# A change to a kernel

A Trainium2 kernel in raw Bass. Each change is traced through the code before it is run; then its result is given, and at the end why.

## The inputs

From the reference program:

~~~python
D_MODEL = 1024
BATCH = 1
SEQ = 2048
DEPTH = 1
N_MIXERS = 4
BLOCK = 128
EPS = 1e-6
SB_HEADS = 16
SB_HEAD_DIM = D_MODEL // SB_HEADS
SB_WIDTH = SB_HEADS * SB_HEAD_DIM
GM_WIDTH = 2 * D_MODEL
GM_CHUNK = 128
GM_GROUPS = 16
CV_WIDTH = 2 * D_MODEL
CV_KERNEL = 31
FX_HEADS = 16
FX_HEAD_DIM = D_MODEL // FX_HEADS
FX_WIDTH = FX_HEADS * FX_HEAD_DIM
kernel_name = "hybrid_sb_gmlp_conv_fox_trunk"
_drawn_inputs = setup_inputs
def setup_inputs(seed: int = 0) -> dict:
    key = jax.random.key(seed)
    ks = iter(jax.random.split(key, 32))
    nA, nB, nC, nD = _layer_counts()
    f32 = jnp.float32
    def nrm(shape, scale):
        return jax.random.normal(next(ks), shape, f32) * scale
    def gain(n, width):
        return 1.0 + nrm((n, width), 0.02)
    d_in = D_MODEL ** -0.5
    return {
        "x": nrm((BATCH, SEQ, D_MODEL), 1.0),
        "a_norm": gain(nA, D_MODEL),
        "a_w_in": nrm((nA, D_MODEL, 4 * SB_WIDTH), d_in),
        "a_w_out": nrm((nA, SB_WIDTH, D_MODEL), SB_WIDTH ** -0.5),
        "b_norm": gain(nB, D_MODEL),
        "b_w_in": nrm((nB, D_MODEL, 3 * GM_WIDTH), d_in),
        "b_v_ln_g": gain(nB, GM_WIDTH),
        "b_v_ln_b": nrm((nB, GM_WIDTH), 0.02),
        "b_w_s": nrm((nB, GM_GROUPS, GM_CHUNK, GM_CHUNK), GM_CHUNK ** -0.5),
        "b_b_s": 1.0 + nrm((nB, GM_GROUPS, GM_CHUNK), 0.1),
        "b_w_out": nrm((nB, GM_WIDTH, D_MODEL), GM_WIDTH ** -0.5),
        "c_norm": gain(nC, D_MODEL),
        "c_w_in": nrm((nC, D_MODEL, 3 * CV_WIDTH), d_in),
        "c_conv_w": nrm((nC, CV_KERNEL, CV_WIDTH), CV_KERNEL ** -0.5),
        "c_conv_b": nrm((nC, CV_WIDTH), 0.02),
        "c_ln_g": gain(nC, CV_WIDTH),
        "c_ln_b": nrm((nC, CV_WIDTH), 0.02),
        "c_w_out": nrm((nC, CV_WIDTH, D_MODEL), CV_WIDTH ** -0.5),
        "d_norm": gain(nD, D_MODEL),
        "d_w_in": nrm((nD, D_MODEL, 4 * FX_WIDTH + FX_HEADS), d_in),
        "d_b_f": 3.0 + nrm((nD, FX_HEADS), 0.5),
        "d_w_out": nrm((nD, FX_WIDTH, D_MODEL), FX_WIDTH ** -0.5),
        "final_norm": 1.0 + nrm((D_MODEL,), 0.02),
    }
def setup_inputs(seed=0):
    import zlib
    import numpy as np
    out = dict(_drawn_inputs(seed))
    spreads = {}
    factors = {'a_norm': 4.658, 'final_norm': 2.825}
    for name, (base, spread) in spreads.items():
        noise = np.random.default_rng([zlib.crc32(name.encode()), seed]).standard_normal(out[name].shape)
        drawn = base * np.exp(spread * noise) if base else spread * noise
        out[name] = __import__('jax').numpy.asarray(drawn.astype(out[name].dtype))
    for name, factor in factors.items():
        out[name] = (out[name] * factor).astype(out[name].dtype)
    return out
~~~

## The kernel

This version passes the check below. Parts that the changes do not touch are left out, as marked.

~~~python
import concourse.bass as bass
from concourse import mybir
from contextlib import ExitStack
F32 = mybir.dt.float32
F32R = mybir.dt.float32r
BF16 = mybir.dt.bfloat16
ALU = mybir.AluOpType
ACT = mybir.ActivationFunctionType
P = 128
S = 2048
D = 1024
H = 16
DH = D // H
KT = D // P
NB = S // P
CH = 512
NC = S // CH
CB = CH // P
EPS = 1e-6
Z_SCALE = DH ** -0.5
HD = D // 2
HH = H // 2
GB = 2
GT = GB * P
SCRATCH = 1024
KB = 1024
AT_IDENT = SCRATCH + 128
AT_HT_HI = AT_IDENT + 512
AT_HT_LO = AT_HT_HI + 64 * KB
BASE = AT_HT_LO + 64 * KB
AT_W = [(BASE + 8 * KB * b, BASE + 8 * KB * b + 4 * KB) for b in range(2)]
AT_Y = BASE + 16 * KB
AT_Q = [BASE + 86 * KB, BASE + 92 * KB]
AT_U = BASE + 32 * KB
AT_RT = BASE + 56 * KB
AT_DV = BASE + 72 * KB
AT_PAIR = BASE + 80 * KB
AT_OST = BASE + 82 * KB
AT_A = BASE + 84 * KB
AT_B = BASE + 85 * KB
AT_MASK = BASE + 88 * KB
AT_VT = BASE + 90 * KB
AT_SMALL = AT_VT + 512
AT_WV = [(BASE, BASE + 16 * KB), (BASE + 32 * KB, BASE + 48 * KB)]
AT_XT = [BASE + 64 * KB, BASE + 68 * KB, BASE + 72 * KB]
AT_XROW = [BASE + 76 * KB, BASE + 84 * KB]
AT_VST = BASE + 80 * KB
AT_JUNK = BASE + 92 * KB
AT_VFIRST = AT_U + 16 * KB
AT_WSTAGE = [(BASE + a * KB, BASE + b * KB) for a, b in ((16, 24), (20, 28), (84, 76))]
RW = len(AT_WSTAGE)
AT_WO_HI = AT_HT_HI
AT_WO_LO = AT_HT_LO
AT_SLOT = [(AT_HT_HI + 32 * KB, AT_HT_HI + 40 * KB, AT_HT_LO + 32 * KB),
           (AT_HT_HI + 48 * KB, AT_HT_HI + 56 * KB, AT_HT_LO + 48 * KB)]
AT_SLOT += [(BASE + at * KB, BASE + (at + 8) * KB, BASE + (at + 16) * KB) for at in (0, 24, 48)]
AT_XAGAIN = [AT_HT_LO + 40 * KB, AT_HT_LO + 44 * KB, BASE + 72 * KB, BASE + 76 * KB]
AT_NORM_ROW = AT_HT_LO + 56 * KB
AT_JUNK2 = AT_HT_LO + 60 * KB
AT_STAT2 = AT_HT_LO + 62 * KB
def place(nc, name, shape, dt, offset):
    return nc.alloc_sbuf_tensor_at(name, shape, dt, offset=offset)
def as_f32(ap):
    return ap.bitcast(F32)
QPM = 3 * KT
LAST_G = KT - 2
def column_tiles():
    tiles = []
    for i in range(KT):
        tiles += [("k", i), ("q", i)]
        if i >= 2:
            tiles.append(("g", i - 2))
    return tiles + [("g", i) for i in range(LAST_G, KT)]
# ... lines 74 to 82 left out
    first, last = number["g", LAST_G], number["g", KT - 1]
    order += [(first, 2), (first, 0), (last, 2), (last, 0), (first, 1), (last, 1), (first, 3), (last, 3)]
    return [(t, 2 * c + f) for t, c in order for f in range(2)]
TILES = column_tiles()
GROUPS = projection_groups()
NT = len(TILES)
NG = len(GROUPS)
GROUP_OF = {(TILES[t][0], TILES[t][1], c // 2): g for g, (t, c) in enumerate(GROUPS)}
FIRST_G = [min(g for g, (t, _) in enumerate(GROUPS) if t == n) for n in range(NT)]
FINAL_G = [max(g for g, (t, _) in enumerate(GROUPS) if t == n) for n in range(NT)]
def high_stores(g):
    return sum(16 for t, _ in GROUPS[:g + 1] if TILES[t][0] != "g")
def low_stores(g):
    return 16 * (g + 1)
GATES_STORED = low_stores(NG - 1)
def column_tile_index(tile):
    kind, pair = tile
    return {"q": 0, "k": KT, "g": 2 * KT}[kind] + pair
STEPS = [(h, c, j, r) for h in range(H) for c in range(NC) for j in range(c, NC) for r in range(CB)]
HS = len(STEPS) // H
NS = len(STEPS)
PAIR = 2
NU = NS // CB
LEAD = 2
RU, RO = 3, 1
HALF = P // 2
GW = CH // 2
LEAD_SCORES = LEAD * CB
TURN_AFTER = 4
WARM = 9
BEFORE = 10
def groups_of_slots():
    slots, g, s = {}, BEFORE, -LEAD
    while g < NG:
        two = s < 0 or s % (HS // CB) == 0 or s % (4 * HS // CB) == 2 * HS // CB + 4
        slots[s] = list(range(g, min(g + (2 if two else 1), NG)))
        g, s = g + len(slots[s]), s + 1
    return slots
SLOT_GROUPS = groups_of_slots()
DONE = [-LEAD_SCORES - 1] * BEFORE + [CB * n + CB - 1 for n in sorted(SLOT_GROUPS) for _ in SLOT_GROUPS[n]]
LOAD_W = {DONE[FINAL_G[t - 2]] + 1: t for t in range(2, NT)}
HI_W = {n + 5: t for n, t in LOAD_W.items()}
PARTS = 4
WO_FROM = [DONE[GROUP_OF["g", KT - 1, c]] + 1 for c in range(2)]
WO_AT = {WO_FROM[k // (KT // 2)] + k % (KT // 2): k for k in range(KT)}
WO_HIGH_AT = {n + 6: k for n, k in WO_AT.items()}
def each_head(offsets):
    return {max(HS * h + at, -LEAD_SCORES): (h, j) for h in range(H) for j, at in enumerate(offsets) if h or j > 1}
PAIR_LOAD = each_head((-36, -24, -14, -2))
PAIR_DIF = each_head((-32, -20, -12, 0))
PAIR_HI = each_head((-28, -18, -6, 2))
PAIR_LO = each_head((-26, -16, -4, 4))
TG = S // GT
OUTM = GB * 2 * QPM
RG = len(AT_SLOT)
RX = len(AT_XAGAIN)
SHORT_FROM = DONE[GROUP_OF["g", KT - 1, 2]] + 1
LAST_K_FROM = NS - HS + 4 * CB + 3
REST_FROM = DONE[NG - 1] + 1
PIECE = 2
PIECES = KT // PIECE
PIECE_STEP = [SHORT_FROM + 8, SHORT_FROM + 11, SHORT_FROM + 14, LAST_K_FROM + 4] + [REST_FROM + at for at in (6, 7, 8, 10)]
LAST_PIECE_STEP = PIECE_STEP[-1] + 8
SUM_AT = {n: i for i, n in enumerate(PIECE_STEP)}
GATE_AT = {n + 4: i for i, n in enumerate(PIECE_STEP)}
HIGH_AT = {n + 8: i for i, n in enumerate(PIECE_STEP)}
OUT_SLOT = NU - 2
LAST_SLOT = LAST_PIECE_STEP // CB
def score_cols(m):
    _, c, j, r = STEPS[m]
    return r * P if j == c else 0
def sigma_block(m):
    _, c, j, r = STEPS[m]
    return CB - 1 - r if j == c else r
def turn_width(m):
    _, c, j, _ = STEPS[m]
    return (sigma_block(m) + 1) * P if j == c else CH
def chunk_end(u):
    h, c, j, _ = STEPS[CB * u]
    return NC * h + c if j == NC - 1 else None
def blocks_before(m):
    return turn_width(m - 1) // P if m % PAIR else 0
def blocks_of_pair(p):
    return (turn_width(PAIR * p) + turn_width(PAIR * p + 1)) // P
def inside(u):
    return 0 <= u < NU
CHAIN = 5
def rms_chain(nc, dve, chain, count, mean_sq, root, recip, tmp):
    def link(ins):
        nonlocal count
        ins.then_inc(chain, 1)
        count = count + 1
        dve.wait_ge(chain, count)
# ... lines 176 to 181 left out
def all_stages(nc, x, xT, a_norm, w_v, w_qkg, w_out, wo_low_parts, v_dram, qk_hi, qk_lo, g_dram, o_hi, o_lo,
                         final_norm, out):
    with ExitStack() as ctx:
        def sem(name):
            return ctx.enter_context(nc.semaphore(name))
        def sems(name, count):
            return [sem(f"{name}{n}") for n in range(count)]
# ... lines 189 to 216 left out
        u_t = [[place(nc, f"u{n}_{r}", [P, CH], F32, AT_U + 2 * KB * (CB * n + r)) for r in range(CB)] for n in range(RU)]
# ... lines 218 to 238 left out
        def pb(name):
            return ctx.enter_context(nc.psum_tensor(name, [P, CH], F32))
        z_ps = [pb(f"z_ps{n}") for n in range(3)]
        turn_ps = [ctx.enter_context(nc.psum_tensor(f"turn_ps{n}", [P, 2, CH], F32)) for n in range(2)]
        t_ps = [turn_ps[n // 2][:, n % 2, :] for n in range(4)]
        o_ps = pb("o_ps")
        p_ps = z_ps[1:]
# ... lines 246 to 287 left out
        s_plo = sem("made_lo_ready")
        s_k = sems("k_chunk_loaded", NC)
        s_q = sems("q_chunk_loaded", 2)
        s_const = sem("constants_ready")
        s_z = sem("scores_ready")
        s_u = sem("u_ready")
# ... lines 294 to 336 left out
        LAST = NB - 1
        LAST_PARTS = [slice(0, CH), slice(CH, CH + CH // 2), slice(CH + CH // 2, D)]
        def block_of(s):
            return s // CB, slice((s % CB) * P, (s % CB + 1) * P)
        def piece_ks(i):
            k = i % PIECES * PIECE
            return slice(k, k + PIECE)
        def y_banks(n):
            return y_ps[max(n - 1, 0) % len(y_ps)]
        last_banks = y_banks(LAST) + [y_banks(LAST - 3)[0]]
        def half(f):
            return slice(f * KT // 2, (f + 1) * KT // 2)
        def quarter(q):
            return slice(2 * q, 2 * q + 2)
        def loads_of_xT(n):
            return n // 3 + (1 if n % 3 == 2 else 0)
        def v_stored(eng, v):
            eng.wait_ge(s_vout[v % 2], sum(32 if n % NB else 16 for n in range(v % 2, v + 1, 2)))
        def turned(p):
            return turn_ps[p % 2][:, :, 0:blocks_of_pair(p) * HALF].rearrange("p half (t n) -> p half t n", n=HALF)
        def by_halves(tile, p):
            return tile[:, 0:blocks_of_pair(p) * P].rearrange("p (t half n) -> p half t n", half=2, n=HALF)
        def bank_of(g):
            if g < BEFORE:
                return p_ps[g % 2]
            return p_ps[SLOT_GROUPS[DONE[g] // CB].index(g)]
        def dv_free(eng, h, j):
            if h and j < NC - 1:
                eng.wait_ge(s_dvused, (NC - 1) * (h - 1) + j + 1)
            if h and j == NC - 1:
                eng.wait_ge(s_o, NC * h)
        with nc.Block() as block:
            @block.sync
            def _(sp):
                def load_x(s):
                    if s >= 2:
                        sp.wait_ge(s_sumsq, s - 1)
                    sp.dma_start(xrow[s % 2][:], x[s * P:(s + 1) * P, :]).then_inc(s_x[s % 2], 16)
                def load_xT(n):
                    if n >= 3:
                        sp.wait_ge(s_hlo, n - 2)
                    sp.dma_start(xt[n % 3][:], xT[n % NB]).then_inc(s_xT[n % 3], 16)
                def load_first(b, q):
                    sp.dma_start(xt[b][:, quarter(q), :], xT[b][:, quarter(q), :]).then_inc(s_xTq[b][q], 16)
                def load_wv_first(k):
                    sp.dma_start(wv_raw[0][:, k, :], w_v[0, :, k, :]).then_inc(s_wvraw[0][k], 16)
                def load_wv_second(q):
                    sp.dma_start(wv_raw[1][:, quarter(q), :], w_v[1, :, quarter(q), :]).then_inc(s_wvraw[1][q], 16)
                def load_pair(h, j):
                    d = NC * h + j
                    if d:
                        sp.wait_ge(s_dlo, d)
                    blocks = slice(j * CB, (j + 1) * CB)
                    sp.dma_start(va[:], v_dram[h, 0:P, blocks, :]).then_inc(s_va, 16)
                    sp.dma_start(vb[:], v_dram[h, 1:P + 1, blocks, :]).then_inc(s_va, 16)
                def load_w(t):
                    if t >= 2:
                        sp.wait_ge(s_p, FINAL_G[t - 2] + 1)
                    sp.dma_start(w_raw[t % 2][:], w_qkg[column_tile_index(TILES[t])]).then_inc(s_wraw[t % 2], 16)
                def load_out_weight(k):
                    if k == 0:
                        sp.wait_ge(s_sumsq, NB)
                    if k >= RW:
                        sp.wait_ge(s_wost[k % RW], 16 * (k // RW))
                    sp.dma_start(stage_raw[k % RW][:], w_out[k * P:(k + 1) * P, :]).then_inc(s_woraw[k % RW], 16)
                def store_out_weight(k):
                    rows = slice(k * P, (k + 1) * P)
                    sp.wait_ge(s_wolo, k + 1)
                    sp.dma_start(wo_low_parts[rows, :], as_f32(stage_lo[k % RW][:])).then_inc(s_wost[k % RW], 16)
                def out_weights_stored(k):
                    for n in range(RW):
                        sp.wait_ge(s_wost[n], 16 * len(range(n, k + 1, RW)))
                def load_k(h, j):
                    sp.wait_ge(s_ghi, high_stores(GROUP_OF["k", h // 2, j]))
                    sp.wait_ge(s_gst, low_stores(GROUP_OF["k", h // 2, j]))
                    if h:
                        sp.wait_ge(s_z, STEPS.index((h - 1, j, j, CB - 1)) + 1)
                    rows, cols = slice(D + h * DH, D + (h + 1) * DH), slice(j * CH, (j + 1) * CH)
                    for tile, src in ((k_hi, qk_hi), (k_lo, qk_lo)):
                        sp.dma_start(as_f32(tile[0:HALF, cols]), src[rows, cols]).then_inc(s_k[j], 16)
                        sp.dma_start(as_f32(tile[HALF:P, cols]), src[rows, cols]).then_inc(s_k[j], 16)
                def load_q(h, c):
                    sp.wait_ge(s_ghi, high_stores(GROUP_OF["q", h // 2, c]))
                    sp.wait_ge(s_gst, low_stores(GROUP_OF["q", h // 2, c]))
                    before = (h, c - 2) if c >= 2 else (h - 1, c + 2)
                    if before[0] >= 0:
                        sp.wait_ge(s_z, STEPS.index((*before, NC - 1, CB - 1)) + 1)
                    rows, cols = slice(h * DH, (h + 1) * DH), slice(c * CH, (c + 1) * CH)
                    for tile, src in ((q_hi, qk_hi), (q_lo, qk_lo)):
                        blocks = src[rows, cols].rearrange("p (i two t) -> p two i t", two=PAIR, t=P)
                        for odd in range(PAIR):
                            here = as_f32(tile[c % 2][odd * HALF:(odd + 1) * HALF, :]).rearrange("p (i t) -> p i t", t=P)
                            sp.dma_start(here, blocks[:, odd]).then_inc(s_q[c % 2], 16)
                def chunk_stored(c):
                    sp.wait_ge(s_oout[c % RO], 32 * ((NC * (H - 1) + c) // RO + 1))
                def load_group(t, k, loaded):
                    rows, cols = slice(k.start * P, k.stop * P), slice(t * GT, (t + 1) * GT)
                    for tile, src in ((oa, o_hi), (ob, o_lo), (gt, g_dram)):
                        sp.dma_start(tile[t % RG][:, k, :], src[rows, cols].rearrange("(k p) t -> p k t", p=P)).then_inc(loaded, 16)
                def load_xy(b):
                    if b >= RX:
                        sp.wait_ge(s_stored[b % RX], 16 * (b // RX))
                    sp.dma_start(xy[b % RX][:], x[b * P:(b + 1) * P, :]).then_inc(s_xy[b % RX], 16)
                load_wv_first(0)
                sp.dma_start(norm_col[:], a_norm).then_inc(s_norm, 16)
                load_first(0, 0)
                load_wv_first(1)
                load_first(1, 0)
                for q in range(1, KT // 2):
                    load_wv_first(2 * q)
                    load_first(0, q)
# ... lines 448 to 487 left out
                for n in range(-LEAD_SCORES, NS):
# ... lines 489 to 513 left out
                    if n in WO_AT:
# ... lines 515 to 517 left out
                        rows = slice(k * P, (k + 1) * P)
                        sp.dma_start(wo_raw[:, k, :], w_out[rows, :]).then_inc(s_woagain[k], 16)
                        sp.dma_start(as_f32(wo_lo[:, k, :]), wo_low_parts[rows, :]).then_inc(s_wolow, 16)
                    if n == SHORT_FROM:
                        sp.wait_ge(s_p, GROUP_OF["g", KT - 1, 2] + 1)
# ... lines 523 to 536 left out
                    if n == NS - 2:
                        sp.wait_ge(s_z, NS)
                        sp.wait_ge(s_gst, GATES_STORED)
                        chunk_stored(1)
                        load_group(2, slice(0, KT), s_in[2])
                    if n == NS - 1:
                        sp.wait_ge(s_t, NS // PAIR)
                        load_group(3, slice(0, KT), s_in[3])
                sp.wait_ge(s_o, H * NC)
# ... lines 546 to 563 left out
            def _(pool):
# ... lines 565 to 572 left out
                def weight_normed(t, ks):
                    if ks.start == 0:
                        pool.wait_ge(s_wraw[t % 2], 16 * (t // 2 + 1))
                    for k in ks:
                        last = nc.gpsimd.tensor_scalar(w_raw[t % 2][:, k, :], w_raw[t % 2][:, k, :], norm_col[:, k:k + 1], None, ALU.mult)
                    if ks.stop == KT:
                        last.then_inc(s_wnormed, 1)
                def weight_lo(t, ks):
                    if ks.start == 0:
                        pool.wait_ge(s_whi, t + 1)
                    for k in ks:
                        last = nc.gpsimd.tensor_tensor(w_lo[t % 2][:, k, :], w_raw[t % 2][:, k, :],
                                                       as_f32(w_hi[t % 2][:, k, :]), ALU.subtract)
                    if ks.stop == KT:
                        last.then_inc(s_wlo, 1)
                def dif(h, j):
                    d = NC * h + j
                    pool.wait_ge(s_va, 32 * (d + 1))
                    nc.gpsimd.tensor_tensor(va[:], vb[:], va[:], ALU.subtract).then_inc(s_dif, 1)
                def dv_low(h, j):
                    d = NC * h + j
                    pool.wait_ge(s_dhi, d + 1)
                    blocks = slice(j * CB, (j + 1) * CB)
                    nc.gpsimd.tensor_tensor(dv_head[:, blocks, DH:P], va[:], as_f32(dv_head[:, blocks, 0:DH]),
                                            ALU.subtract).then_inc(s_dlo, 1)
# ... lines 598 to 617 left out
            def _(pe):
                def turn_scale(s):
                    c, tok = block_of(s)
                    pe.wait_ge(s_chain, CHAIN * (s + 1))
                    nc.tensor.transpose(row_ps[c][:, tok], scale[:, s:s + 1].to_broadcast([P, P]), ident[:]).then_inc(s_row, 1)
                def products(v, ks):
                    f, (c, tok) = v // NB, block_of(v % NB)
                    for k in ks:
                        for n, (a, b) in enumerate(((hT_hi, wv_hi[f]), (hT_hi, wv_lo[f]), (hT_lo, wv_hi[f]))):
                            last = nc.tensor.matmul(v_ps[v % len(v_ps)][:], a[:, c, k, tok], b[:, k, :],
                                                    start=(k == 0 and n == 0), stop=(k == KT - 1 and n == 2))
                    return last
                pe.wait_ge(s_ident, 2)
                for _ in range(WARM):
                    nc.tensor.matmul(z_ps[0][:, 0:P], ident[:], ident[:], start=True, stop=True)
                for q in range(KT // 2):
                    for v in range(2):
                        if q == KT // 2 - 1:
                            pe.wait_ge(s_hlo, v + 1)
                        else:
                            pe.wait_ge(s_qlo, 2 * q + v + 1)
                        for k in range(2 * q, 2 * q + 2):
                            if v == 0:
                                pe.wait_ge(s_wvlo, k + 1)
                            last = products(v, [k])
                        if q == KT // 2 - 1:
                            last.then_inc(s_v, 1)
                for v in range(2, 2 * NB):
                    if v == 2:
# ... lines 647 to 653 left out
                    products(v, range(KT // 2))
                    if TURN_AFTER <= v < NB + TURN_AFTER:
                        turn_scale(v - TURN_AFTER)
                    if v == 2:
                        pe.wait_ge(s_hlo, v + 1)
                    products(v, range(KT // 2, KT)).then_inc(s_v, 1)
                def project(g):
                    t, c = GROUPS[g]
                    cols = slice(c % 2 * GW, (c % 2 + 1) * GW)
                    if g == FIRST_G[t]:
                        pe.wait_ge(s_wlo, t + 1)
                    if t < 2:
                        pe.wait_ge(s_hlo, NB + (c // 2 + 1) * CB)
                    for n in range(QPM):
                        k, (a, b) = n // 3, ((w_hi, hT_hi), (w_hi, hT_lo), (w_lo, hT_hi))[n % 3]
                        last = nc.tensor.matmul(bank_of(g)[:, 0:GW], a[t % 2][:, k, :], b[:, c // 2, k, cols],
                                                start=(n == 0), stop=(n == QPM - 1))
                    last.then_inc(s_p, 1)
                def scores(m, banks):
                    _, c, j, r = STEPS[m]
                    tau = slice(r // PAIR * P, (r // PAIR + 1) * P)
                    for n, (a, b) in enumerate(((q_hi, k_hi), (q_lo, k_hi), (q_hi, k_lo))):
                        for odd in range(PAIR):
                            rows = slice(odd * HALF, (odd + 1) * HALF)
                            lo = score_cols(m + odd)
                            sig = slice(j * CH + lo, (j + 1) * CH)
                            last = nc.tensor.matmul(banks[odd][:, 0:CH - lo], a[c % 2][rows, tau], b[rows, sig],
                                                    start=(n == 0), stop=(n == 2))
                            if n == 2:
                                last.then_inc(s_z, 1)
                def scores_first(u):
                    h, c, j, _ = STEPS[CB * u]
                    if c == 0:
                        pe.wait_ge(s_k[j], 64 * (h + 1))
                    if j == c:
                        pe.wait_ge(s_q[c % 2], 64 * (2 * h + c // 2 + 1))
                    if u:
                        pe.wait_ge(s_u, CB * u)
                    pe.wait_ge(s_plo, SLOT_GROUPS[u - LEAD - 1][0] + 1 if u else BEFORE)
                    scores(CB * u, z_ps[0:2])
                def scores_second(u):
                    pe.wait_ge(s_u, CB * u + 1)
                    if u:
                        pe.wait_ge(s_plo, SLOT_GROUPS[u - LEAD - 1][-1] + 1)
                    scores(CB * u + PAIR, (z_ps[2], z_ps[0]))
                def turns(p):
                    for m in range(PAIR * p, PAIR * p + PAIR):
                        _, c, j, _ = STEPS[m]
                        r = sigma_block(m)
                        for t in range(turn_width(m) // P):
                            lo = t * P if j == c else 0
                            at = (blocks_before(m) + t) * HALF
                            for half in range(2):
                                rows = slice(half * HALF, (half + 1) * HALF)
                                last = nc.tensor.transpose(turn_ps[p % 2][:, half, at:at + HALF],
                                                           u_t[m // CB % RU][t][rows, r * P - lo:(r + 1) * P - lo], ident[rows, rows])
                    last.then_inc(s_t, 1)
                def weigh(m):
                    h, c, j, r = STEPS[m]
                    w = turn_width(m)
                    if c == 0 and r == 0:
                        pe.wait_ge(s_dlo, NC * h + j + 1)
                    begin, end = j == c and r == 0, j == NC - 1 and r == CB - 1
                    if begin and NC * h + c:
                        pe.wait_ge(s_ost, NC * h + c)
                    p = m // PAIR
                    if m % PAIR == 0:
                        pe.wait_ge(s_lo, p + 1)
                    here = slice(blocks_before(m) * P, blocks_before(m) * P + w)
                    weights = dv_head[:, j * CB + sigma_block(m), :]
                    nc.tensor.matmul(o_ps[:, 0:w], weights, rt_hi[p % 2][:, here], start=begin, stop=False)
                    last = nc.tensor.matmul(o_ps[:, 0:w], weights, rt_lo[p % 2][:, here], start=False, stop=end)
                    if end:
                        last.then_inc(s_o, 1)
                    elif j == c and r == CB - 1:
                        last.then_inc(s_dvused, 1)
                def put_out(start, stop):
                    for i in range(start, stop):
                        t, half, m = i // OUTM, i // QPM, i % QPM
                        n, f, k = half // 2, half % 2, m // 3
                        if i == 0:
                            pe.wait_ge(s_woparts, KT)
                            pe.wait_ge(s_wolow, 16 * KT)
                            pe.wait_ge(s_plo, NG)
                            pe.wait_ge(s_u, NS)
                        if half == 0 and m % (3 * PIECE) == 0:
                            pe.wait_ge(s_plow, k // PIECE + 1)
                        if i == OUTM:
                            pe.wait_ge(s_plow, 2 * PIECES)
                        if t >= 2 and i % OUTM == 0:
                            pe.wait_ge(s_mlo, t - 1)
                        if m == 0 and n == 1:
                            pe.wait_ge(s_res, f + 1)
                        if m == 0 and n == len(y_ps):
                            pe.wait_ge(s_ost, H * NC)
                        if m == 0 and n >= len(y_ps) + 1:
                            pe.wait_ge(s_res, 2 * (n - len(y_ps)) + f + 1)
                        a, b = ((m_hi, wo_hi), (m_hi, wo_lo), (m_lo, wo_hi))[m % 3]
                        tok = slice(n % GB * P, (n % GB + 1) * P)
                        last = nc.tensor.matmul(y_banks(n)[f][:], a[t % RG][:, k, tok], b[:, k, f * CH:(f + 1) * CH],
                                                start=(m == 0), stop=(m == QPM - 1))
                        if m == QPM - 1:
                            last.then_inc(s_y, 1)
                for g in range(BEFORE):
                    if g < 2:
                        pe.wait_ge(s_vst, 2 * NB)
                    else:
                        pe.wait_ge(s_plo, g - 1)
                    project(g)
                pe.wait_ge(s_vfirst, 16)
                for k in range(KT):
                    last = nc.tensor.transpose(t_ps[3][:, k * NB:(k + 1) * NB], v_first[:, k * P:(k + 1) * P], ident[0:NB, 0:NB])
                last.then_inc(s_vturned, 1)
                for s in range(-LEAD, NU):
                    if inside(s + LEAD):
                        scores_first(s + LEAD)
                    if s == 0:
                        pe.wait_ge(s_vT, 1)
                    if inside(s):
                        pe.wait_ge(s_r, CB * s + CB)
                        turns(2 * s)
                        turns(2 * s + 1)
                    if inside(s + LEAD):
                        scores_second(s + LEAD)
                    for n, g in enumerate(SLOT_GROUPS.get(s, [])):
                        if inside(s + LEAD):
                            pe.wait_ge(s_u, CB * (s + LEAD) + 2 + n)
                        project(g)
                    if s >= OUT_SLOT:
                        put_out((s - OUT_SLOT) * QPM, (s - OUT_SLOT + 1) * QPM)
                    if inside(s):
                        for m in range(CB * s, CB * s + CB):
                            weigh(m)
                put_out((NU - OUT_SLOT) * QPM, TG * OUTM - QPM)
                pe.wait_ge(s_res, 2 * (LAST - 3) + 2)
                for cols, bank in zip(LAST_PARTS[1:], last_banks[1:]):
                    for k in range(KT):
                        for n, (a, b) in enumerate(((m_hi, wo_hi), (m_hi, wo_lo), (m_lo, wo_hi))):
                            last = nc.tensor.matmul(bank[:, 0:cols.stop - cols.start],
                                                    a[(TG - 1) % RG][:, k, (GB - 1) * P:GB * P], b[:, k, cols],
                                                    start=(k == 0 and n == 0), stop=(k == KT - 1 and n == 2))
                    last.then_inc(s_y, 1)
            @block.scalar
            def _(act):
                def square(s):
                    act.wait_ge(s_x[s % 2], 16 * (s // 2 + 1))
                    if s:
                        act.wait_ge(s_sumsq, s)
                    nc.scalar.activation(junk[:], xrow[s % 2][:], ACT.Square, accum_out=stat[:, s, 0:1]).then_inc(s_sumsq, 1)
                def root(s):
                    act.wait_ge(s_mean, s + 1)
                    nc.scalar.activation(stat[:, s, 2:3], stat[:, s, 1:2], ACT.Sqrt).then_inc(s_root, 1)
                def h_hi(n):
                    c, tok = block_of(n % NB)
                    if n < NB:
                        act.wait_ge(s_xT[n % 3], 16 * loads_of_xT(n))
                    else:
                        act.wait_ge(s_scaled, n - NB + 1)
                        act.wait_ge(s_v, n + 1)
                    nc.scalar.activation(hT_hi[:, c, :, tok], xt[n % 3][:], ACT.Copy).then_inc(s_hhi, 1)
                def first_hi(b, q):
                    c, tok = block_of(b)
                    act.wait_ge(s_xTq[b][q], 16)
                    nc.scalar.activation(hT_hi[:, c, quarter(q), tok], xt[b][:, quarter(q), :],
                                         ACT.Copy).then_inc(s_hhi if q == KT // 2 - 1 else s_qhi, 1)
                def third_hi(f):
                    c, tok = block_of(2)
                    act.wait_ge(s_xThalf if f == 0 else s_xT[2], 16)
                    nc.scalar.activation(hT_hi[:, c, half(f), tok], xt[2][:, half(f), :],
                                         ACT.Copy).then_inc(s_halfhi if f == 0 else s_hhi, 1)
                def wv_high(f, k):
                    act.wait_ge(s_wvraw[f][k if f == 0 else k // 2], 16)
                    nc.scalar.activation(wv_hi[f][:, k, :], wv_raw[f][:, k, :], ACT.Copy, scale=norm_col[:, k:k + 1]).then_inc(s_wvhi, 1)
                def empty_v(v):
# ... lines 828 to 834 left out
                    heads = slice(f * HH, (f + 1) * HH)
                    rows = vst[v % 2][:].rearrange("p (h n) -> p h n", h=HH)
                    act.dma_start(v_dram[heads, 0:P, t, :].rearrange("h p n -> p h n"), rows).then_inc(s_vout[v % 2], 16)
                    if t:
                        act.dma_start(v_dram[heads, P:P + 1, t - 1, :].rearrange("h p n -> p h n"), rows[0:1]).then_inc(s_vout[v % 2], 16)
                def dv_hi(h, j):
                    d = NC * h + j
                    act.wait_ge(s_dif, d + 1)
                    dv_free(act, h, j)
                    nc.scalar.activation(dv_head[:, j * CB:(j + 1) * CB, 0:DH], va[:], ACT.Copy).then_inc(s_dhi, 1)
                def weight_hi(t):
                    act.wait_ge(s_wnormed, t + 1)
                    nc.scalar.activation(w_hi[t % 2][:], w_raw[t % 2][:], ACT.Copy).then_inc(s_whi, 1)
                def made_high(g):
                    kind = TILES[GROUPS[g][0]][0]
                    act.wait_ge(s_p, g + 1)
                    if g:
                        act.wait_ge(s_plo, g)
                        act.wait_ge(s_ghi, high_stores(g - 1))
                    if kind == "g":
                        nc.scalar.activation(as_f32(made_hi[:]), bank_of(g)[:, 0:GW], ACT.Sigmoid).then_inc(s_phi, 1)
                    else:
                        nc.scalar.activation(made_hi[:], bank_of(g)[:, 0:GW], ACT.Copy).then_inc(s_phi, 1)
                def made_place(g):
                    t, c = GROUPS[g]
                    kind, pair = TILES[t]
                    row = pair * P + (D if kind == "k" else 0)
                    return kind, slice(row, row + P), slice(c * GW, (c + 1) * GW)
                def store_high(g):
                    kind, rows, cols = made_place(g)
                    if kind != "g":
                        act.wait_ge(s_phi, g + 1)
                        act.dma_start(qk_hi[rows, cols], as_f32(made_hi[:])).then_inc(s_ghi, 16)
                def store_low(g):
                    kind, rows, cols = made_place(g)
                    act.wait_ge(s_plo, g + 1)
                    act.dma_start((g_dram if kind == "g" else qk_lo)[rows, cols], as_f32(made_lo[:])).then_inc(s_gst, 16)
                def out_weight_hi(k):
                    act.wait_ge(s_woraw[k % RW], 16 * (k // RW + 1))
                    nc.scalar.activation(stage_hi[k % RW][:], stage_raw[k % RW][:], ACT.Copy).then_inc(s_wohi, 1)
                def out_weight_high(k):
                    act.wait_ge(s_woagain[k], 16)
                    nc.scalar.activation(wo_hi[:, k, :], wo_raw[:, k, :], ACT.Copy).then_inc(s_woparts, 1)
                def stick(m):
                    w = CH - score_cols(m)
                    r = m % CB
                    act.wait_ge(s_z, m + 1)
                    nc.scalar.activation(u_t[(m // CB) % RU][r][:, 0:w], z_ps[r % 3][:, 0:w],
                                         ACT.Sigmoid, scale=-Z_SCALE).then_inc(s_u, 1)
                def hi(p):
                    act.wait_ge(s_t, p + 1)
                    nc.scalar.activation(by_halves(rt_hi[p % 2][:], p), turned(p), ACT.Copy).then_inc(s_hi, 1)
                def empty(e):
                    act.wait_ge(s_o, e + 1)
                    if e >= RO:
                        act.wait_ge(s_oout[e % RO], 32 * (e // RO))
                    nc.scalar.activation(o_st[e % RO][:], o_ps[:], ACT.Copy).then_inc(s_ost, 1)
                def store_o(e):
                    h, c = e // NC, e % NC
                    rows, cols = slice(h * DH, (h + 1) * DH), slice(c * CH, (c + 1) * CH)
                    act.wait_ge(s_ost, e + 1)
                    act.dma_start(o_hi[rows, cols], o_st[e % RO][0:DH, :]).then_inc(s_oout[e % RO], 16)
                    act.dma_start(o_lo[rows, cols], o_st[e % RO][DH:P, :]).then_inc(s_oout[e % RO], 16)
                def piece_start(i):
                    t, k = i // PIECES, piece_ks(i)
                    act.wait_ge(s_psum, i + 1)
                    for j in range(k.start, k.stop):
                        for b in range(GB):
                            part = oa[t][:, j, b * P:(b + 1) * P]
                            first = t * GB + b
                            last = nc.scalar.activation(part, part, ACT.Identity, bias=vT[:, j, first:first + 1])
                    last.then_inc(s_pstart, 1)
                def piece_high(i):
                    t, k = i // PIECES, piece_ks(i)
                    act.wait_ge(s_pgated, i + 1)
                    nc.scalar.activation(m_hi[t][:, k, :], oa[t][:, k, :], ACT.Copy).then_inc(s_phigh, 1)
                def gated_high(t):
                    act.wait_ge(s_gated, t - 1)
                    nc.scalar.activation(m_hi[t % RG][:], oa[t % RG][:], ACT.Copy).then_inc(s_mhi, 1)
                def y_root(n):
                    act.wait_ge(s_ymean, n + 1)
                    nc.scalar.activation(stat2[:, n % RX, 2:3], stat2[:, n % RX, 1:2], ACT.Sqrt).then_inc(s_yroot, 1)
                def finish(n):
                    act.wait_ge(s_res, 2 * n + 2)
                    if n:
                        act.wait_ge(s_ysq, n)
                    nc.scalar.activation(junk2[:], xy[n % RX][:], ACT.Square, accum_out=stat2[:, n % RX, 0:1]).then_inc(s_ysq, 1)
                    y_root(n)
                    act.wait_ge(s_out, n + 1)
                    act.dma_start(out[n * P:(n + 1) * P, :], xy[n % RX][:]).then_inc(s_stored[n % RX], 16)
                def finish_last():
                    for f, cols in enumerate(LAST_PARTS):
                        act.wait_ge(s_res, 2 * LAST + f + 1)
                        act.wait_ge(s_ysq, LAST + f)
                        nc.scalar.activation(junk2[:, cols], xy[LAST % RX][:, cols], ACT.Square, scale=D ** -0.5,
                                             accum_out=last_sums[:, f:f + 1]).then_inc(s_ysq, 1)
                    y_root(LAST)
                    act.wait_ge(s_out, LAST + 1)
                    act.dma_start(out[LAST * P:(LAST + 1) * P, 0:CH], xy[(LAST + 1) % RX][:, 0:CH]).then_inc(s_stored[LAST % RX], 16)
# ... lines 934 to 1014 left out
            def _(dve):
                def mean(s):
                    dve.wait_ge(s_sumsq, s + 1)
                    nc.vector.tensor_scalar(stat[:, s, 1:2], stat[:, s, 0:1], 1.0 / D, EPS, ALU.mult, ALU.add).then_inc(s_mean, 1)
                def chain(s):
                    dve.wait_ge(s_root, s + 1)
                    rms_chain(nc, dve, s_chain, CHAIN * s, stat[:, s, 1:2], stat[:, s, 2:3], scale[:, s:s + 1], stat[:, s, 3:4])
                def scaled(s):
                    n = NB + s
                    c, tok = block_of(s)
                    dve.wait_ge(s_xT[n % 3], 16 * loads_of_xT(n))
                    dve.wait_ge(s_row, s + 1)
                    row = row_ps[c][:, tok].unsqueeze(1).to_broadcast([P, KT, P])
                    nc.vector.tensor_tensor(xt[n % 3][:], xt[n % 3][:], row, ALU.mult).then_inc(s_scaled, 1)
                def h_lo(n):
                    c, tok = block_of(n % NB)
                    dve.wait_ge(s_hhi, n + 1)
                    nc.vector.tensor_tensor(hT_lo[:, c, :, tok], xt[n % 3][:], as_f32(hT_hi[:, c, :, tok]),
                                            ALU.subtract).then_inc(s_hlo, 1)
                def first_lo(b, q):
                    c, tok = block_of(b)
                    last = q == KT // 2 - 1
                    dve.wait_ge(s_hhi if last else s_qhi, b + 1 if last else 2 * q + b + 1)
                    nc.vector.tensor_tensor(hT_lo[:, c, quarter(q), tok], xt[b][:, quarter(q), :],
                                            as_f32(hT_hi[:, c, quarter(q), tok]), ALU.subtract).then_inc(s_hlo if last else s_qlo, 1)
                def third_lo(f):
                    c, tok = block_of(2)
                    dve.wait_ge(s_halfhi if f == 0 else s_hhi, 1 if f == 0 else 3)
                    nc.vector.tensor_tensor(hT_lo[:, c, half(f), tok], xt[2][:, half(f), :], as_f32(hT_hi[:, c, half(f), tok]),
                                            ALU.subtract).then_inc(s_halflo if f == 0 else s_hlo, 1)
                def wv_low(f, k):
                    dve.wait_ge(s_wvhi, KT * f + k + 1)
                    nc.vector.scalar_tensor_tensor(wv_lo[f][:, k, :], wv_raw[f][:, k, :], norm_col[:, k:k + 1],
                                                   as_f32(wv_hi[f][:, k, :]), ALU.mult, ALU.subtract).then_inc(s_wvlo, 1)
                def out_weight_lo(k):
                    dve.wait_ge(s_wohi, k + 1)
                    nc.vector.tensor_tensor(stage_lo[k % RW][:], stage_raw[k % RW][:], as_f32(stage_hi[k % RW][:]),
                                            ALU.subtract).then_inc(s_wolo, 1)
                def made_low(g):
                    kind = TILES[GROUPS[g][0]][0]
                    dve.wait_ge(s_phi, g + 1)
                    if g:
                        dve.wait_ge(s_gst, low_stores(g - 1))
                    if kind == "g":
                        nc.vector.tensor_tensor(as_f32(made_lo[:]), bank_of(g)[:, 0:GW], as_f32(made_hi[:]), ALU.mult).then_inc(s_plo, 1)
                    else:
                        nc.vector.tensor_tensor(made_lo[:], bank_of(g)[:, 0:GW], as_f32(made_hi[:]), ALU.subtract).then_inc(s_plo, 1)
                def scan(m):
                    _, c, j, r = STEPS[m]
                    u = u_t[(m // CB) % RU][r][:, 0:CH - score_cols(m)]
                    start, other, op = 1.0, unbroken[:, 0:CH - score_cols(m)], ALU.max
                    if j != c:
# ... lines 1067 to 1069 left out
                        dve.wait_ge(s_r, m - CB + 1)
                    dve.wait_ge(s_u, m + 1)
                    nc.vector.tensor_tensor_scan(u, u, other, start, ALU.mult, op).then_inc(s_r, 1)
                def lo(p):
                    dve.wait_ge(s_hi, p + 1)
                    nc.vector.tensor_tensor(by_halves(rt_lo[p % 2][:], p), turned(p),
                                            by_halves(as_f32(rt_hi[p % 2][:]), p), ALU.subtract).then_inc(s_lo, 1)
                def piece_sum(i):
                    t, k = i // PIECES, piece_ks(i)
                    dve.wait_ge(s_in[t], 48)
                    if i == PIECES - 1:
                        dve.wait_ge(s_first, 48)
                    nc.vector.tensor_tensor(oa[t][:, k, :], oa[t][:, k, :], ob[t][:, k, :], ALU.add).then_inc(s_psum, 1)
                def piece_gate(i):
                    t, k = i // PIECES, piece_ks(i)
                    dve.wait_ge(s_pstart, i + 1)
                    nc.vector.tensor_tensor(oa[t][:, k, :], oa[t][:, k, :], gt[t][:, k, :], ALU.mult).then_inc(s_pgated, 1)
                def piece_low(i):
                    t, k = i // PIECES, piece_ks(i)
                    dve.wait_ge(s_phigh, i + 1)
                    nc.vector.tensor_tensor(m_lo[t][:, k, :], oa[t][:, k, :], as_f32(m_hi[t][:, k, :]), ALU.subtract).then_inc(s_plow, 1)
                def group_start(t):
                    dve.wait_ge(s_in[t % RG], 48 * (t // RG + 1))
                    nc.vector.tensor_tensor(oa[t % RG][:], oa[t % RG][:], ob[t % RG][:], ALU.add).then_inc(s_sum, 1)
                    dve.wait_ge(s_sum, t - 1)
                    blocks = oa[t % RG][:].rearrange("p k (b t) -> p k b t", t=P)
                    start_v = vT[:, :, t * GB:(t + 1) * GB].unsqueeze(3).to_broadcast([P, KT, GB, P])
                    nc.vector.tensor_tensor(blocks, blocks, start_v, ALU.add).then_inc(s_start, 1)
                def gated(t):
                    dve.wait_ge(s_start, t - 1)
                    nc.vector.tensor_tensor(oa[t % RG][:], oa[t % RG][:], gt[t % RG][:], ALU.mult).then_inc(s_gated, 1)
                def gated_low(t):
                    dve.wait_ge(s_mhi, t - 1)
                    nc.vector.tensor_tensor(m_lo[t % RG][:], oa[t % RG][:], as_f32(m_hi[t % RG][:]), ALU.subtract).then_inc(s_mlo, 1)
                def residual(n, f):
                    if f == 0:
                        dve.wait_ge(s_xy[n % RX], 16 * (n // RX + 1))
                    dve.wait_ge(s_y, 2 * n + f + 1)
                    cols = slice(f * CH, (f + 1) * CH)
                    nc.vector.tensor_tensor(xy[n % RX][:, cols], y_banks(n)[f][:], xy[n % RX][:, cols], ALU.add).then_inc(s_res, 1)
                def norm_block(n):
                    st = stat2[:, n % RX]
                    dve.wait_ge(s_ysq, n + 1)
                    nc.vector.tensor_scalar(st[:, 1:2], st[:, 0:1], 1.0 / D, EPS, ALU.mult, ALU.add).then_inc(s_ymean, 1)
                    dve.wait_ge(s_yroot, n + 1)
                    rms_chain(nc, dve, s_ychain, CHAIN * n, st[:, 1:2], st[:, 2:3], st[:, 3:4], st[:, 0:1])
                    nc.vector.scalar_tensor_tensor(xy[n % RX][:], xy[n % RX][:], st[:, 3:4], norm_row[:], ALU.mult, ALU.mult).then_inc(s_out, 1)
                def last_block():
# ... lines 1118 to 1121 left out
                    for f, (cols, bank) in enumerate(zip(LAST_PARTS, last_banks)):
                        dve.wait_ge(s_y, 2 * LAST + f + 1)
                        nc.vector.tensor_tensor(here[:, cols], bank[:, 0:cols.stop - cols.start], here[:, cols], ALU.add).then_inc(s_res, 1)
                        dve.wait_ge(s_res, 2 * LAST + f + 1)
                        nc.vector.tensor_tensor(scaled_y[:, cols], here[:, cols], norm_row[:, cols], ALU.mult).then_inc(s_scaledy, 1)
                        if f == 1:
                            dve.wait_ge(s_ysq, LAST + 2)
# ... lines 1129 to 1142 left out
                    for f in range(2):
                        cols = slice(f * CH, (f + 1) * CH)
                        nc.vector.tensor_scalar(scaled_y[:, cols], scaled_y[:, cols], st[:, 3:4], st[:, 0:1], ALU.mult, ALU.mult).then_inc(s_out, 1)
                nc.vector.memset(none[:], 0.0).then_inc(s_zero, 1)
                for q in range(KT // 2):
# ... lines 1148 to 1210 left out
def stick_breaking_layer(nc, x, xT, a_norm, w_v, w_qkg, w_out, final_norm, out):
    def scratch(name, shape, dt):
        return nc.dram_tensor(name, shape, dt, kind="Internal").ap()
    v_dram = scratch("v_rows", [H, P + 1, NB, DH], F32)
    qk_hi = scratch("qk_hi_cols", [2 * D, S], F32)
    qk_lo = scratch("qk_lo_cols", [2 * D, S], F32)
    g_dram = scratch("gate_cols", [D, S], F32)
    o_hi = scratch("o_hi_cols", [D, S], F32)
    o_lo = scratch("o_lo_cols", [D, S], F32)
    wo_low_parts = scratch("w_out_lo_rows", [D, D], F32)
    all_stages(nc, x, xT, a_norm, w_v, w_qkg, w_out, wo_low_parts, v_dram, qk_hi, qk_lo, g_dram, o_hi, o_lo, final_norm, out)
def kernel(**inputs):
# ... lines 1223 to 1239 left out
    args = [nc.dram_tensor(name, a.shape, mybir.dt.from_np(a.dtype), kind="ExternalInput").ap() for name, a in arrays.items()]
    out = nc.dram_tensor("out", (S, D), F32, kind="ExternalOutput").ap()
# ... lines 1242 to 1245 left out
~~~

## The check

Each version is built for the chip and then run in the instruction-level simulator with its race detector on. The run must end, and the outputs must be finite and agree with the reference within bounds. A version can fail by a data race, a semaphore race, a deadlock, NaN or inf, wrong values, a read of memory that it has not written, or a refusal by the build. The simulator fills memory that was never written with NaN and refuses most reads of bytes that still belong to an earlier tile.

## Change 1, to the kernel above

~~~diff
--- before.py
+++ after.py
@@ -356,10 +356,20 @@
             return turn_ps[p % 2][:, :, 0:blocks_of_pair(p) * HALF].rearrange("p half (t n) -> p half t n", n=HALF)
         def by_halves(tile, p):
             return tile[:, 0:blocks_of_pair(p) * P].rearrange("p (t half n) -> p half t n", half=2, n=HALF)
+        def diagonal(u):
+            return STEPS[CB * u][1] == STEPS[CB * u][2]
+        def score_bank(m):
+            bank, lo = m % CB % 3, 0
+            if diagonal(m // CB) and m % CB == CB - 1:
+                bank, lo = 1, CH - P
+            return z_ps[bank][:, lo:lo + CH - score_cols(m)]
         def bank_of(g):
             if g < BEFORE:
                 return p_ps[g % 2]
-            return p_ps[SLOT_GROUPS[DONE[g] // CB].index(g)]
+            s = DONE[g] // CB
+            if g != SLOT_GROUPS[s][0]:
+                return z_ps[2]
+            return z_ps[0 if inside(s + LEAD) and diagonal(s + LEAD) else 1]
         def dv_free(eng, h, j):
             if h and j < NC - 1:
                 eng.wait_ge(s_dvused, (NC - 1) * (h - 1) + j + 1)
@@ -423,10 +433,10 @@
                         sp.wait_ge(s_z, STEPS.index((*before, NC - 1, CB - 1)) + 1)
                     rows, cols = slice(h * DH, (h + 1) * DH), slice(c * CH, (c + 1) * CH)
                     for tile, src in ((q_hi, qk_hi), (q_lo, qk_lo)):
-                        blocks = src[rows, cols].rearrange("p (i two t) -> p two i t", two=PAIR, t=P)
-                        for odd in range(PAIR):
-                            here = as_f32(tile[c % 2][odd * HALF:(odd + 1) * HALF, :]).rearrange("p (i t) -> p i t", t=P)
-                            sp.dma_start(here, blocks[:, odd]).then_inc(s_q[c % 2], 16)
+                        blocks = src[rows, cols].rearrange("p (r t) -> p r t", t=P)
+                        for low, rs in enumerate((slice(0, CB, 3), slice(1, 3))):
+                            here = as_f32(tile[c % 2][low * HALF:(low + 1) * HALF, :]).rearrange("p (i t) -> p i t", t=P)
+                            sp.dma_start(here, blocks[:, rs]).then_inc(s_q[c % 2], 16)
                 def chunk_stored(c):
                     sp.wait_ge(s_oout[c % RO], 32 * ((NC * (H - 1) + c) // RO + 1))
                 def load_group(t, k, loaded):
@@ -669,16 +679,15 @@
                         last = nc.tensor.matmul(bank_of(g)[:, 0:GW], a[t % 2][:, k, :], b[:, c // 2, k, cols],
                                                 start=(n == 0), stop=(n == QPM - 1))
                     last.then_inc(s_p, 1)
-                def scores(m, banks):
+                def scores(m):
                     _, c, j, r = STEPS[m]
                     tau = slice(r // PAIR * P, (r // PAIR + 1) * P)
                     for n, (a, b) in enumerate(((q_hi, k_hi), (q_lo, k_hi), (q_hi, k_lo))):
-                        for odd in range(PAIR):
-                            rows = slice(odd * HALF, (odd + 1) * HALF)
-                            lo = score_cols(m + odd)
-                            sig = slice(j * CH + lo, (j + 1) * CH)
-                            last = nc.tensor.matmul(banks[odd][:, 0:CH - lo], a[c % 2][rows, tau], b[rows, sig],
-                                                    start=(n == 0), stop=(n == 2))
+                        for step in (m, m + 1):
+                            low = step % CB in (1, 2)
+                            rows = slice(low * HALF, (low + 1) * HALF)
+                            sig = slice(j * CH + score_cols(step), (j + 1) * CH)
+                            last = nc.tensor.matmul(score_bank(step), a[c % 2][rows, tau], b[rows, sig], start=(n == 0), stop=(n == 2))
                             if n == 2:
                                 last.then_inc(s_z, 1)
                 def scores_first(u):
@@ -689,13 +698,13 @@
                         pe.wait_ge(s_q[c % 2], 64 * (2 * h + c // 2 + 1))
                     if u:
                         pe.wait_ge(s_u, CB * u)
-                    pe.wait_ge(s_plo, SLOT_GROUPS[u - LEAD - 1][0] + 1 if u else BEFORE)
-                    scores(CB * u, z_ps[0:2])
+                    pe.wait_ge(s_plo, SLOT_GROUPS[u - LEAD - 1][0] + 1 if u else BEFORE - 1)
+                    scores(CB * u)
                 def scores_second(u):
-                    pe.wait_ge(s_u, CB * u + 1)
-                    if u:
-                        pe.wait_ge(s_plo, SLOT_GROUPS[u - LEAD - 1][-1] + 1)
-                    scores(CB * u + PAIR, (z_ps[2], z_ps[0]))
+                    if not diagonal(u):
+                        pe.wait_ge(s_u, CB * u + 1)
+                    pe.wait_ge(s_plo, SLOT_GROUPS[u - LEAD - 1][-1] + 1 if u else BEFORE)
+                    scores(CB * u + PAIR)
                 def turns(p):
                     for m in range(PAIR * p, PAIR * p + PAIR):
                         _, c, j, _ = STEPS[m]
@@ -767,17 +776,19 @@
                 for s in range(-LEAD, NU):
                     if inside(s + LEAD):
                         scores_first(s + LEAD)
+                        if diagonal(s + LEAD):
+                            scores_second(s + LEAD)
                     if s == 0:
                         pe.wait_ge(s_vT, 1)
                     if inside(s):
                         pe.wait_ge(s_r, CB * s + CB)
                         turns(2 * s)
                         turns(2 * s + 1)
-                    if inside(s + LEAD):
+                    if inside(s + LEAD) and not diagonal(s + LEAD):
                         scores_second(s + LEAD)
                     for n, g in enumerate(SLOT_GROUPS.get(s, [])):
                         if inside(s + LEAD):
-                            pe.wait_ge(s_u, CB * (s + LEAD) + 2 + n)
+                            pe.wait_ge(s_u, CB * (s + LEAD) + (3 if n else 1 if diagonal(s + LEAD) else 2))
                         project(g)
                     if s >= OUT_SLOT:
                         put_out((s - OUT_SLOT) * QPM, (s - OUT_SLOT + 1) * QPM)
@@ -879,7 +890,7 @@
                     w = CH - score_cols(m)
                     r = m % CB
                     act.wait_ge(s_z, m + 1)
-                    nc.scalar.activation(u_t[(m // CB) % RU][r][:, 0:w], z_ps[r % 3][:, 0:w],
+                    nc.scalar.activation(u_t[(m // CB) % RU][r][:, 0:w], score_bank(m),
                                          ACT.Sigmoid, scale=-Z_SCALE).then_inc(s_u, 1)
                 def hi(p):
                     act.wait_ge(s_t, p + 1)
~~~

### Trace

1. The hunks in the diff's order.
 - Helpers: `diagonal(u)` and `score_bank(m)` are new. `bank_of(g)` now picks `z_ps[2]` for a slot's second group, and `z_ps[0]` or `z_ps[1]` for its first.
 - `load_q`: the upper partition half takes query blocks 0 and 3, the lower half 1 and 2, on `s_q`.
 - `scores`: destinations come from `score_bank`, rows from `low`.
 - `scores_first`/`scores_second`: changed `s_plo` counts, and no `s_u` wait in the second on a diagonal unit.
 - PE loop: a diagonal unit's second half moves ahead of the turns, and the projection's `s_u` counts change.
 - `stick`: reads `score_bank(m)`.

2. Is the query layout consistent? `slice(0, CB, 3)` gives blocks 0 and 3, `slice(1, 3)` gives 1 and 2. In `scores`, r=0 reads rows 0:64, tau 0 (block 0), and r=1 reads rows 64:128, tau 0 (block 1). r=2 reads rows 64:128, tau 1 (block 2), and r=3 reads rows 0:64, tau 1 (block 3). Both halves of `k_hi` and `k_lo` hold the same keys by `load_k`. Four DMAs of 16 per `load_q` still give the 64 that `pe.wait_ge(s_q[c % 2], 64 * ...)` expects. Values match.

3. Are the shapes right? On a diagonal unit `score_cols` is 0, 128, 256, 384, so widths are 512, 384, 256, 128. `score_bank` gives z0[0:512], z1[0:384], z2[0:256] and, for r=3, z1[384:512]. Off the diagonal all widths are 512, in banks 0, 1, 2, 0. `stick` uses `w = CH - score_cols(m)`, equal to each view. No column overlaps between r=1 and r=3.

4. Does `start=True` of r=3 spoil r=1's sums? The Trainium skill's PSUM page states that `first_mm` clears written bits over the whole bank in the written quadrants, leaving data. r=1's group has issued its n=2 matmul before r=3's first, and matmuls complete in program order, so nothing later accumulates into z1[0:384]. Sums survive.

5. Are the projection banks free? Unit 0 is diagonal. `scores_first(0)` waits `s_plo >= 9`, so g=8 in z1 is consumed, and `scores_second(0)` waits 10, covering g=9 in z2. In slot -2 the first group goes to z0 after `s_u >= 1` (r=0 consumed), and the second to z2 after `s_u >= 3` (r=2 consumed). Off the diagonal the first goes to z1 after `4u+2`. Then `scores_first(u)` waits for slot u-3's first group and `scores_second(u)` for its last, so z0, z1 and z2 are all released. For a middle trip, u=4 (c=1, j=1) waits on slot 1's groups and on `s_u >= 16`. These places are covered. `put_out` waits on `s_plo >= NG` and `s_u >= NS` before its first matmul.

6. Can the earlier `scores_second` deadlock? At slot s it waits, before `turns(2s)`, for the last group of slot s-1. For one group this equals the `scores_first` wait already passed. Two groups stand at s = -2, -1, 10k and 24+40k. u=s+3 is then 1, 2, 10k+3 (all off the diagonal) or 27 (index 7 in its head, c=j=2, diagonal). There PE waits for both groups of slot 24 before `turns(50)`. `project` for both was issued in slot 24, and `DONE` assigns both the same step, 99. The ACT and DVE loops that place `made_high` and `made_low` are left out, so the exact neighbour order cannot be read. No cycle appears in the printed lines.

7. Is z1 used by two engines at once on a diagonal unit? Take u=0. PE runs `scores(0)`: r=0 into z0, r=1 into z1, raising `s_z` to 1 and 2. Then `scores_second(0)` runs at once. The line `if not diagonal(u):` removes `pe.wait_ge(s_u, CB * u + 1)`, and the only remaining wait is `s_plo >= 10`, which is about earlier projections. PE then writes r=2 into z2 and r=3 into `z_ps[1][:, 384:512]`.
 Meanwhile ACT's `stick(1)` waits only `s_z >= 2` and reads `z_ps[1][:, 0:384]`. It need not wait for r=3, whose increment is `s_z = 4`. No wait makes PE's r=3 follow `stick(1)`: that would need `s_u >= 2`, and PE's last `s_u` wait is for the previous unit.

8. Do the disjoint columns close that suspicion? The bytes differ, but both engines touch all 128 output partitions of the same 2 KiB bank. The PSUM page states that TensorE writing while ScalarE reads one bank and quadrant collides even at disjoint columns, and asks for semaphore guards by bank. In u=0, `stick(0)` goes first on ACT and delays `stick(1)`, so the six remaining matmuls may finish before the read starts on some schedules. That is timing, not order. The pattern repeats at u=4 (`stick(17)` against step 19), u=7, u=9, and so on to the last unit, u=159, where `s_u >= 636` releases both halves.

9. Do two PE row tiles also meet in z1? r=1 uses rows 64:128, and r=3 uses rows 0:64, after r=2 on rows 64:128. The intervening r=2 sits on r=1's row tile and issues before r=3, which makes an overlap less likely without a semaphore. It is a smaller doubt than step 8, and both lie in the same new bank sharing.

10. Are counts elsewhere intact? `s_z` still rises once per step in m order, so `load_k` and `load_q` thresholds hold. `stick` still raises `s_u` in order, and `scores_first(u+1)` waits `s_u >= 4u+4`, so r=3's z1 slice is consumed before reuse.

11. Weighing: query layout, widths, accumulation bits and projection banks close by quoted lines. The deadlock doubt at u=27 is weak. What stays open is z1 on every diagonal unit: PE's r=3 write and ACT's `stick(1)` read of one PSUM bank, with nothing between them. It is met first at unit 0. The byte ranges are disjoint, so only detection by bank reports it. Forecast: a data race as a PSUM bank conflict, and otherwise a pass.

Verdict before the run: it fails with a data race (chance of passing: 36 in 100).

### Result

The version failed with a data race.

~~~text
PsumBankConflict: PSUM bank conflict (core 0): PE WRITE(z_ps1) and the earlier PE WRITE(z_ps1) both use PSUM bank 1, partitions 0-31, and nothing orders them: the earlier instruction is PE instruction #1047 and engine PE is only synchronized with PE instructions through #1033. PSUM collision: two Tensor Engine matmuls from different row tiles (stationary operands at SBUF partitions 64 and 0, tiling mode 64x128) write the same PSUM bank quadrant (partitions 0-127 and 0-127) without ordering. The PE array runs different row tiles of one tiling mode concurrently; on trn2 this is NRT error 1004 (PSUM_COLLISION) at 4 or more fp32 columns per matmul and silently wrong sums at 1-2 columns.
Prior Instruction I-3384 :  PE Matmult out=[dt.float32@z_ps1_set:[[512, 128], [1, 384]]] in=[dt.float32r@k_lo_twice_83_set+131200:[[2048, 64], [1, 384]], dt.float32r@q_hi0_84_set+16384:[[256, 64], [1, 128]]] start_tensor_calc=False stop_tensor_calc=True tile_size=(64, 128) tile_position=(64, 0)  update:S[scores_ready]++1
Current Instruction I-3387 :  PE Matmult out=[dt.float32@z_ps1_set+384:[[512, 128], [1, 128]]] in=[dt.float32r@k_hi_twice_82_set+384:[[2048, 64], [1, 128]], dt.float32r@q_hi0_84_set+128:[[256, 64], [1, 128]]] start_tensor_calc=True stop_tensor_calc=False tile_size=(64, 128) tile_position=(0, 0) 
~~~

## Trying a fix

Step 9 found it: prior I-3384 (r=1, partition 64, z_ps1) and current I-3387 (r=3, partition 0, column 384) are unordered PE row tiles. A repair must give both one row tile, hence alternating query halves; step 7's `stick` read must also follow r=3.

~~~diff
--- before.py
+++ after.py
@@ -435,5 +435,5 @@
                     for tile, src in ((q_hi, qk_hi), (q_lo, qk_lo)):
                         blocks = src[rows, cols].rearrange("p (r t) -> p r t", t=P)
-                        for low, rs in enumerate((slice(0, CB, 3), slice(1, 3))):
+                        for low, rs in enumerate((slice(0, CB, 2), slice(1, CB, 2))):
                             here = as_f32(tile[c % 2][low * HALF:(low + 1) * HALF, :]).rearrange("p (i t) -> p i t", t=P)
                             sp.dma_start(here, blocks[:, rs]).then_inc(s_q[c % 2], 16)
@@ -685,5 +685,5 @@
                     for n, (a, b) in enumerate(((q_hi, k_hi), (q_lo, k_hi), (q_hi, k_lo))):
                         for step in (m, m + 1):
-                            low = step % CB in (1, 2)
+                            low = step % PAIR
                             rows = slice(low * HALF, (low + 1) * HALF)
                             sig = slice(j * CH + score_cols(step), (j + 1) * CH)
@@ -890,5 +890,5 @@
                     w = CH - score_cols(m)
                     r = m % CB
-                    act.wait_ge(s_z, m + 1)
+                    act.wait_ge(s_z, m + (3 if r == 1 and diagonal(m // CB) else 1))
                     nc.scalar.activation(u_t[(m // CB) % RU][r][:, 0:w], score_bank(m),
                                          ACT.Sigmoid, scale=-Z_SCALE).then_inc(s_u, 1)
~~~

r=1 and r=3 now share the lower row tile, so queue order suffices in z1, and `stick(4u+1)` waits for `s_z` 4u+4, after r=3's last write. Off the diagonal, r=0 and r=3 differ in row tile, but the kept `s_u` wait orders them. The new risk is a deadlock at unit 27, should the left-out ACT loop place slot 24's second `made_high` after `stick(109)`; `DONE` of 99 makes that unlikely. Chance of passing: 85 in 100.

The patched version passed the check.

The patched version, not run on a chip, passed, so unit 27 did not deadlock; the forecast's reason rested on the left-out ACT loop. The patch cures the fault but gives up the new query layout and `stick(4u+1)`'s overlap with r=3. That wait was not tested alone. "A repair must give both one row tile" is false: a semaphore wait would order them too. "must also follow" is likewise false: r=3 could wait for the read.

## Why change 1 failed

The Trainium skill's PSUM page decides: different row tiles of one tiling mode may not write one bank and quadrant at the same time, and software must order them. Before the change, r=0 and r=3 shared `z_ps[0]`, and `pe.wait_ge(s_u, CB * u + 1)` separated them, as `s_u` rises only after `stick` has waited for `s_z`.

A chip risks error 1004, which the message names, if the writes overlap. Whether they do here is timing, not run.

The trace in hindsight. The outcome was reached mainly by another pair: steps 7 and 8 blamed ACT's read, while the message names two PE writes, which only step 9 treats as a hazard. Step 9's "It is a smaller doubt than step 8" is false: that pair was reported. Its "less likely" was a timing guess.

Step 11 left that pair out of "What stays open". Step 4's "Sums survive" overreaches, since it assumed no concurrent row tiles. Step 7's "PE's last `s_u` wait is for the previous unit" is false at u=0: `if u:` skips that wait, so none precedes.

The ACT hazard is real by the code but was not reported. The patched version removes it: `stick(4u+1)` waits for `s_z` 4u+4. Step 6's doubt rested on left-out ACT and DVE loops; the patched version keeps that early `scores_second`, and ended. Step 6's list of units is also short: `s % (4 * HS // CB)` gives slots 64, 104 and 144 two groups as well, so the diagonal units 67, 107 and 147 wait in the same way as 27, and the fix's forecast left them out too.

To carry over. Another engine's read or write of that bank and quadrant must be ordered against the matmuls whatever their row tiles.
